# A change to a kernel

A Trainium2 kernel in Tile. Each change is traced through the code before it is run; then its result is given, and at the end why.

## The inputs

From the reference program:

~~~python
D_MODEL = 2048
BATCH = 1
SEQ = 512
DEPTH = 2
CHUNK = 64
N_META = 16
D_A = D_MODEL // 2
CONV_WIDTH = 31
H_B = 8
DH_B = D_MODEL // (2 * H_B)
D_C = D_MODEL // 8
H_IDX = 16
D_IDX = 64
TOPK_MAX = 256
Q_BLOCK = 128
N_BUCKETS = 32
MAX_DISTANCE = 128
D_MIX_EVEN = D_A + H_B * DH_B
EVEN_SPLITS = (D_A, D_A, D_A, H_B * DH_B, D_C, H_B * DH_B, H_IDX * D_IDX, D_IDX, H_IDX)
P_EVEN = sum(EVEN_SPLITS)
H_C = 16
DK_C = D_MODEL // H_C
DV_C = D_MODEL // H_C
D_REC = H_C * DK_C
N_EVEN = (DEPTH + 1) // 2
N_ODD = DEPTH // 2
RMS_EPS = 1e-6
LN_EPS = 1e-5
NEG_INF = -1e30
kernel_name = 'chunk_causal_hybrid_conv_dsa_hgrn2'
_drawn_inputs = setup_inputs
def setup_inputs(seed: int = 0) -> dict:
    key = jax.random.key(seed)
    ks = jax.random.split(key, 20)
    nrm = lambda k, shape, s: jax.random.normal(k, shape, jnp.float32) * s
    return {
        'x': nrm(ks[0], (BATCH, SEQ, D_MODEL), 1.0),
        'meta_tokens': nrm(ks[1], (N_META, D_MODEL), 1.0),
        'norm_gain': 1.0 + nrm(ks[2], (DEPTH, D_MODEL), 0.02),
        'final_norm_gain': 1.0 + nrm(ks[3], (D_MODEL,), 0.02),
        'rel_bias_table': nrm(ks[4], (N_BUCKETS, H_B), 0.5),
        'w_in_even': nrm(ks[5], (N_EVEN, D_MODEL, P_EVEN), D_MODEL ** -0.5),
        'conv_w': nrm(ks[6], (N_EVEN, CONV_WIDTH, D_A), CONV_WIDTH ** -0.5),
        'conv_b': nrm(ks[7], (N_EVEN, D_A), 0.01),
        'conv_ln_gain': 1.0 + nrm(ks[8], (N_EVEN, D_A), 0.02),
        'conv_ln_bias': nrm(ks[9], (N_EVEN, D_A), 0.01),
        'kv_norm_gain': 1.0 + nrm(ks[10], (N_EVEN, D_C), 0.02),
        'w_uk': nrm(ks[11], (N_EVEN, H_B, D_C, DH_B), D_C ** -0.5),
        'w_uv': nrm(ks[12], (N_EVEN, H_B, D_C, DH_B), D_C ** -0.5),
        'w_out_even': nrm(ks[13], (N_EVEN, D_MIX_EVEN, D_MODEL), D_MIX_EVEN ** -0.5),
        'w_in_odd': nrm(ks[14], (N_ODD, D_MODEL, 4 * D_REC), D_MODEL ** -0.5),
        'lb_logits': nrm(ks[15], (DEPTH, D_REC), 0.1),
        'rec_norm_gain': 1.0 + nrm(ks[16], (N_ODD, D_REC), 0.02),
        'w_out_odd': nrm(ks[17], (N_ODD, D_REC, D_MODEL), D_REC ** -0.5),
    }
def setup_inputs(seed=0):
    import zlib
    import numpy as np
    out = dict(_drawn_inputs(seed))
    spreads = {}
    factors = {'norm_gain': 2.893,
     'final_norm_gain': 8.64,
     'conv_b': 8.0,
     'conv_ln_gain': 31.73,
     'conv_ln_bias': 58.231,
     'kv_norm_gain': 8.0,
     'lb_logits': 8.0,
     'rec_norm_gain': 25.773}
    for name, (base, spread) in spreads.items():
        noise = np.random.default_rng([zlib.crc32(name.encode()), seed]).standard_normal(out[name].shape)
        drawn = base * np.exp(spread * noise) if base else spread * noise
        out[name] = __import__('jax').numpy.asarray(drawn.astype(out[name].dtype))
    for name, factor in factors.items():
        out[name] = (out[name] * factor).astype(out[name].dtype)
    return out
~~~

## The kernel

This version passes the check below. Parts that the changes do not touch are left out, as marked.

~~~python
import math
from contextlib import ExitStack
import numpy as np
import concourse.bass as bass
import concourse.bass_isa as bass_isa
import concourse.tile as tile
from concourse import mybir
from concourse._compat import with_exitstack
F32 = mybir.dt.float32
F32R = mybir.dt.float32r
F16 = mybir.dt.float16
U8 = mybir.dt.uint8
I32 = mybir.dt.int32
BF16 = mybir.dt.bfloat16
AF = mybir.ActivationFunctionType
OP = mybir.AluOpType
AX = mybir.AxisListType.X
SEQ = 512
NM = 16
T = SEQ + NM
HT = T // 2
D = 2048
KT = D // 128
HB = 8
NB = 4
# ... lines 26 to 48 left out
V_LB = V_LG + 8
V_KV = V_LB + 8
# ... lines 51 to 54 left out
S_KW, S_QI, S_C, S_GLU, S_GQ, S_GA = 0, 3, 1, 11, 27, 43
S_OE = 51
S_FQV = 67
S_G = S_FQV + 48
S_OO = S_G + 16
NS = S_OO + 16
@with_exitstack
def trunk_kernel(ctx: ExitStack, tc: tile.TileContext, x: bass.AP, w: bass.AP, wukv: bass.AP,
# ... lines 63 to 65 left out
    V, S, G, P, Q = nc.vector, nc.scalar, nc.gpsimd, nc.tensor, nc.sync
    def band(level):
        return tc.high_priority(level * 1000000)
    WGT, EVAC, SIDE, CONV = 5, 4, 3, 2
    consts = ctx.enter_context(tc.tile_pool(name="consts", bufs=1, side="left"))
    wpool = ctx.enter_context(tc.tile_pool(name="wpool", bufs=3, side="left"))
# ... lines 72 to 94 left out
    ones_c = ones_of(1.0 / 256, "ones_c")
    ones_a = ones_of(1.0 / 1024, "ones_a")
    ones_h = cst([128, 128], F32R, "ones_h")
    S.activation(ones_h, ones_c, AF.Copy, scale=2.0)
    eps_r = cst([128, 1], F32, "eps_r")
# ... lines 100 to 110 left out
    def col(c):
        return vec[:, c:c + 1]
    EXP = float(2 ** 23)
    queued = {}
    def all_sum(out, src, op=None):
        queued["G"] = G.partition_all_reduce(out, src, channels=128, reduce_op=op or bass_isa.ReduceOp.add)
    def half_exponent(u, total):
        V.tensor_scalar(u, total.bitcast(I32), 24, 23, op0=OP.logical_shift_right, op1=OP.logical_shift_left)
    def scale_from(total, name, pool=consts):
# ... lines 120 to 123 left out
        back = pool.tile([128, 1], F32, name=name + "b", bufs=1)
# ... lines 125 to 128 left out
    with band(WGT + 1):
        for i, (at, n) in enumerate(((V_G0, 16), (V_G1, 16), (V_LG, 8), (V_LB, 8), (V_KV, 2), (V_RG, 16))):
# ... lines 131 to 133 left out
        V.tensor_tensor(vmax, vmax, vmax, op=OP.mult)
# ... lines 135 to 138 left out
        for i, at in enumerate((V_G0, V_G1)):
            V.tensor_scalar(gains[:, i, :], vec[:, at:at + 16], xscale[i][0], None, op0=OP.mult)
    stat = cst([128, 3, 16], F32, "stat")
    with band(WGT + 1):
        V.memset(stat, 0.0)
    with band(CONV):
        V.tensor_scalar(vec[:, V_CW:V_CB], vec[:, V_CW:V_CB], 0.5, None, op0=OP.mult)
    def load_raw(s, pieces=1):
        w32 = wpool.tile([128, 2048], F32, name="w32", bufs=3)
        n = 2048 // pieces
        for i in range(pieces):
            queued["Q"] = Q.dma_start(w32[:, i * n:(i + 1) * n], w[s, :, i * n:(i + 1) * n])
        return w32
    def square_sum(src, ss):
        junk = wpool.tile([128, 2048], BF16, name="junk", bufs=1)
        S.activation(junk[:, :src.shape[-1]], src, AF.Square, accum_out=ss)
    def scales(total, back):
        u = wpool.tile([128, 1], I32, name="u", bufs=4)
        half_exponent(u, total)
        sc = wpool.tile([128, 1], I32, name="sc", bufs=4)
        V.tensor_scalar(sc, u, -1.0, 204 * EXP, op0=OP.mult, op1=OP.add)
        inv = wpool.tile([128, 1], I32, name="inv", bufs=4)
        V.tensor_scalar(inv, u, back, None, op0=OP.add)
        return sc.bitcast(F32), inv.bitcast(F32)
    def split_weights(src, sc):
        hi = wpool.tile([128, 1024], F16, name="wh", bufs=5)
        lo = wpool.tile([128, 1024], F16, name="wl", bufs=5)
        queued["S"] = S.activation(hi, src, AF.Identity, scale=sc)
        V.scalar_tensor_tensor(lo, src, sc, hi, op0=OP.mult, op1=OP.subtract)
# ... lines 168 to 178 stand in the diff
            known = scales(total, back)
        sc, inv = known
        halves = [split_weights(w32[:, 1024 * n:1024 * (n + 1)], sc) for n in range(2)]
        return [h[0] for h in halves], [h[1] for h in halves], inv
    flow, clock, tasks = [], [0.0], []
    def at(us, job):
        tasks.append((us, len(tasks), job))
    def catch_up(last=False):
        tasks.sort(key=lambda v: v[:2])
        while tasks and (last or tasks[0][0] < clock[0]):
            us, _, job = tasks.pop(0)
# ... lines 190 to 192 left out
            tasks.sort(key=lambda v: v[:2])
    def bank():
# ... lines 195 to 208 stand in the diff
                    kt = half * 8 + k
                    xh, xl = X[kt]
                    ws = slice(k * 128, k * 128 + 128)
                    if xh.shape[-1] == SEQ:
                        sl = slice(0, SEQ)
                    P.matmul(o, hi[half][:, ws], xh[:, sl], start=n == 0 and k == 0, stop=False)
                    P.matmul(o, hi[half][:, ws], xl[:, sl], start=False, stop=False)
                    mm = P.matmul(o, lo[half][:, ws], xh[:, sl], start=False, stop=n == 1 and k == 7)
                    clock[0] += 3 * o.shape[-1] / 2350
                    flow.append((clock[0], mm))
        return parts, inv
    def raw_stripes(X, gain, todo):
        jobs = []
        for w32, m, ring in todo:
            ring = [r or bank for r in ring]
            parts = [(r(), sl) for r, sl in zip(ring, columns(True))]
            jobs.append((w32, m, [(p[:, :sl.stop - sl.start], sl) for p, sl in parts]))
            with band(WGT):
# ... lines 227 to 230 left out
        for k in range(KT):
            for w32, m, parts in jobs:
                for o, sl in parts:
                    queued["P"] = P.matmul(o[:m], w32[:, k * 128:k * 128 + m], X[k][:, sl],
                                           start=k == 0, stop=k == KT - 1)
        return [parts for w32, m, parts in jobs]
    def put(dst, parts, inv):
        o = T - dst.shape[-1]
        for p, sl in parts:
            S.activation(dst[:, sl.start - o:sl.stop - o], p[:dst.shape[0]], AF.Identity, scale=inv)
    def evac(dst, parts, rstd):
        o = T - dst.shape[-1]
        for p, sl in parts:
            V.tensor_tensor(dst[:, sl.start - o:sl.stop - o], p[:dst.shape[0]], rstd[:dst.shape[0], sl],
                            op=OP.mult)
    def split_rounded(pool, src):
        xh = pool.tile([128, T], F32R, name="ch", bufs=2)
        xl = pool.tile([128, T], F32R, name="cl", bufs=2)
        S.activation(xh, src, AF.Identity)
        V.tensor_tensor(xl, src, xh.bitcast(F32), op=OP.subtract)
# ... lines 251 to 257 stand in the diff
        pieces = []
        step = HT if n == T else n
        for o in range(0, n, step):
            p = (ring[len(pieces)] or ps1)()
            for j, s in enumerate(src):
                P.matmul(p[:, :step], ones, s[:, o:o + step], start=j == 0, stop=j == len(src) - 1)
            pieces.append((p[:, :step], slice(o, o + step)))
        return pieces
    def rstd_from(pieces, dst, eps, tmp=None):
        for p, sl in pieces:
            S.activation(dst[:, sl], p, AF.Ln, bias=eps)
            done = S.activation(dst[:, sl], dst[:, sl], AF.Exp, scale=-0.5)
            if tmp is not None:
                t = tmp[:, sl]
                S.activation(t, dst[:, sl], AF.Square)
                V.scalar_tensor_tensor(t, p, eps, t, op0=OP.add, op1=OP.mult)
                S.activation(t, t, AF.Identity, scale=-0.5, bias=c15)
                V.tensor_tensor(dst[:, sl], dst[:, sl], t, op=OP.mult)
        return done
    bdram = dram.tile([HB, 16, BL], F32, name="bdram")
    mbd = dram.tile([HB, 128, T], F32, name="mbd")
    h1d = dram.tile([KT, 128, T], F32, name="h1d")
# ... lines 280 to 286 left out
    def waves(first, sums, at=0):
        steps = [sum_steps(first + 2 * p, first + 2 * p + 1, d, at) for p, d in enumerate(sums)]
        return [t for h in range(len(sums) + 5) for p in range(len(sums)) if 0 <= h - p < 6 for t in steps[p][h - p]]
    def send(todo, n, name="G"):
        with band(CONV), behind(name):
            for _ in range(min(n, len(todo))):
                dst, src, add = todo.pop(0)
                G.dma_start(dst, src, accum_op=OP.add if add else OP.bypass)
    xp = ctx.enter_context(tc.tile_pool(name="xp", bufs=KT, side="left"))
    r1 = tc.tile_pool(name="r1", bufs=2, side="left")
    E = r1.__enter__()
    ev = ExitStack()
    epools = {"es": E, "ek": E}
    def et(shape, dt, name, bufs):
        return epools[EROLE.get(name, "es")].tile(shape, dt, name=name, bufs=bufs)
    for role in ("ec", "ei", "em"):
        epools[role] = ev.enter_context(tc.tile_pool(name=role, bufs=2, side="right"))
    def wide(dt=F32):
        return E.tile([128, 2 * T], dt, name="pa", bufs=4)
    X0 = []
    xin = []
    wc = []
    with band(WGT + 1):
        for k in range(KT):
# ... lines 311 to 318 left out
            if k in (3, 10):
                wc.append(load_raw(S_C + k // 10))
            xin.append(hin)
    sums = []
    with band(EVAC):
        for k in range(KT):
            if k in {0:("acc",2),6:("acc",2),11:("L",5)}:
                acc0 = et([128, T], F32, *{0:("acc",2),6:("acc",2),11:("L",5)}[k])
                sums.append(acc0)
                S.activation(acc0, xin[k], AF.Square)
            else:
                sq = et([128, T], F32, "sq", 3)
                S.activation(sq, xin[k], AF.Square)
                V.tensor_tensor(acc0, acc0, sq, op=OP.add)
    rstd0 = et([128, T], F32, "rstd", 1)
    with band(EVAC):
        queued["S"] = rstd_from(mean_bcast(ones_d, sums, None, ring=(pso, ps1)), rstd0, eps_r)
    with band(WGT):
        for k in range(KT):
# ... lines 338 to 343 stand in the diff
                       ap=[[BL - 8, nq // 8], [-1, 8], [1, ns]])
    def wk(t):
        return NM + 128 * (t + 1)
    kw = et([128, T], F32, "qh", 2)
    ps, cps = raw_stripes(xin, V_G0, [(wkw, 80, (None, None)), (wc[0], 128, (ps1, ps1))])
    cps = [cps] + raw_stripes(xin, V_G0, [(wc[1], 128, (None, ps1))])
    with band(EVAC):
        evac(kw[:80], ps, rstd0)
    wiT = et([128, NB, NM], F32, "wiT", 1)
    with band(SIDE):
        p = ps1()
        with behind("P"):
# ... lines 356 to 360 left out
        G.dma_start(ki[:64], kw[:64])
        G.dma_start(ki[64:], kw[:64])
        kih = epools["ei"].tile([128, T], F32R, name="kih", bufs=1)
        kil = epools["ei"].tile([128, T], F32R, name="kil", bufs=1)
        S.activation(kih, ki, AF.Identity)
        V.tensor_tensor(kil[:64], ki[:64], kih[:64].bitcast(F32), op=OP.subtract)
        V.tensor_tensor(kil[64:], ki[64:], ki[64:], op=OP.subtract)
    back0 = xscale[0][1]
    half0 = cst([128, 1], F32, "half0")
    V.tensor_scalar(half0, back0, -EXP, None, op0=OP.add)
    cn = []
    csq = []
    for j in range(2):
        c = et([128, T], F32, "gb", 2)
        with band(EVAC):
            evac(c, cps[j], rstd0)
        with band(SIDE):
            sq = et([128, T], F32, "sq", 3)
            S.activation(sq, c, AF.Square)
        cn.append(c)
        csq.append(sq)
    with band(SIDE):
        mf = et([128, T], F32, "z", 8)
        G.dma_start(mf[:, :len(LEVELS) * 64], lmask)
# ... lines 385 to 388 left out
        G.dma_start(rt, relt)
        for o in range(0, BL, 352):
            oh = et([128, T], F32, "z", 8)
            G.dma_start(oh[:32, :352], onehot[:, o:o + 352])
            brow = et([128, T], F32, "z", 8)
            p = ps1()
            P.matmul(p[:HB, :352], rt, oh[:32, :352], start=True, stop=True)
# ... lines 396 to 407 stand in the diff
            w32 = wpool.tile([128, 2048], F32, name="w32", bufs=3)[:, :1024]
            Q.dma_start(w32, wukv[pr])
            hi = E.tile([128, 1024], F32R, name="uh", bufs=1)
            lo = E.tile([128, 1024], F32R, name="ul", bufs=1)
            S.activation(hi, w32, AF.Copy)
            V.tensor_tensor(lo, w32, hi.bitcast(F32), op=OP.subtract)
            ss = wpool.tile([128, 1], F32, name="ss", bufs=4)
            square_sum(w32[:, 512:], ss)
            all_sum(stat[:, 2, pr:pr + 1], ss)
        Ks = []
        for hh in range(2):
            Kh = et([128, T], F32, "Kh", 3)
            for half in range(2):
# ... lines 421 to 423 left out
                for k in range(2):
                    ws = slice((2 * hh + k) * 128, (2 * hh + k + 1) * 128)
                    for a, b in ((hi, 0), (hi, 1), (lo, 0)):
                        P.matmul(p[:, :HT], a[:, ws], CX[k][b][:, sl], start=n == 0, stop=n == 5)
                        n += 1
                S.activation(Kh[:, sl], p[:, :HT], AF.Copy, scale=128.0 ** -0.5)
            Ks.append(Kh)
        Vs = [et([128, 5, 128], F32, "Vt", 3) for _ in range(2)]
        for Vh in Vs:
            G.memset(Vh[:, 0, :], 0.0)
        for i, (s0, ns) in enumerate(blocks):
            p = ps1()
            n = 0
            for k in range(2):
                ws = slice(512 + k * 256, 512 + (k + 1) * 256)
                for a, b in ((hi, 0), (hi, 1), (lo, 0)):
                    P.matmul(p[:ns, :256], CX[k][b][:, s0:s0 + ns], a[:, ws], start=n == 0, stop=n == 5)
                    n += 1
            for hh in range(2):
                S.activation(Vs[hh][:ns, i, :], p[:ns, hh * 128:(hh + 1) * 128], AF.Copy)
        return Ks, Vs
    M = []
    for t in range(NB):
        m = et([128, wk(t)], F32, f"mask{t}", 1)
        with band(SIDE):
            G.memset(m, 0.0)
# ... lines 450 to 458 stand in the diff
        lo, up = slice(0, 64), slice(64, 128)
        with band(EVAC):
            for q, hi, lw, hf, other in ((qa, qa, ql, lo, up), (qb, ql, qb, up, lo)):
# ... lines 462 to 468 stand in the diff
            qs = slice(128 * t, 128 * (t + 1))
            with band(SIDE):
                for s0, s1 in (((0, W),) if W <= 512 else ((0, HT), (HT, W))):
                    p = ps1()
                    se = max(s1, s0 + 256)
                    P.matmul(p[:, :se - s0], q[:, qs], kih[:, s0:se], start=True, stop=False)
                    P.matmul(p[:, :se - s0], q[:, qs], kil[:, s0:se], start=False, stop=True)
                    r = et([128, T], F32, "sq", 3)
                    S.activation(r[:, :s1 - s0], p[:, :s1 - s0], AF.Relu)
                    V.scalar_tensor_tensor(M[t][:, s0:s1], r[:, :s1 - s0], wiT[:, t, h:h + 1],
# ... lines 479 to 485 stand in the diff
                m8 = et([128, 8], F32, "m8", 2)
                V.max(m8, M[t])
                V.match_replace(M[t], m8, M[t], TAKEN)
            V.tensor_scalar(M[t], M[t], -2e38, NEG, op0=OP.is_gt, op1=OP.mult)
            queued["K"] = V.memset(M[t][:64, wk(t) - 64:], NEG)
    def select_later(t):
        at(clock[0] + 9.0 + 2.4 * t, lambda: select(t))
    Z = []
    def glu(i):
        ps, inv = stripe(S_GLU + 2 * i, X0, half0)
        g = et([128, T], F32, "gt", 3)
# ... lines 497 to 505 stand in the diff
            put(v, ps, inv)
            V.memset(u[:, :CW - 1], 0.0)
# ... lines 508 to 510 left out
        with band(CONV), behind("K"):
            V.tensor_scalar(z, u[:, :T], col(V_CW + i * CW), col(V_CB + i), op0=OP.mult, op1=OP.add)
            for j in range(1, CW):
                V.scalar_tensor_tensor(z, u[:, j:j + T], col(V_CW + i * CW + j), z, op0=OP.mult, op1=OP.add)
        Z.append(z)
    def gate(s, name, keep=None, known=None):
        ps, inv = stripe(s, X0, back0, keep=keep, known=known)
        catch_up()
        dst = et([128, T], F32, name, 2)
        a = et([128, T], F32, "gt", 3)
        with band(EVAC):
            put(a, ps, inv)
            S.activation(dst, a, AF.Tanh, scale=0.5)
            V.scalar_tensor_tensor(dst, dst, 1.0, a, op0=OP.add, op1=OP.mult)
        return dst
    MB = []
    def attend(h, qh, gb, Kh, Vt):
        state = {}
        base = clock[0]
        def softmax(t, nq, q0, W):
            e = et([128, T], F32, "L", 5)
# ... lines 532 to 539 stand in the diff
            for i, (s0, s1) in enumerate(parts):
                p = ps1()
                P.matmul(p[:nq, :s1 - s0], qh[:, q0:q0 + nq], Kh[:, s0:s1], start=True, stop=True)
# ... lines 543 to 546 left out
            S.activation(L[:nq, :W], L[:nq, :W], AF.Exp, bias=st[:nq, i:i + 1], scale=-1.0,
                         accum_out=st[:nq, 2:3])
            V.reciprocal(st[:nq, 3:4], st[:nq, 2:3])
            S.activation(L[:nq, :W], L[:nq, :W], AF.Identity, scale=st[:nq, 3:4])
            return L
        def rows(t):
            with band(SIDE):
# ... lines 554 to 557 left out
        def turn(t):
            L = state[t]
            with band(SIDE):
# ... lines 561 to 565 left out
                else:
                    for j in range(t + 1):
                        P.transpose(p[:, j * 128:(j + 1) * 128], L[:, NM + 128 * j:NM + 128 * (j + 1)], ident)
                    S.activation(pt[:, 1:t + 2, :], p[:, :128 * (t + 1)], AF.Copy)
# ... lines 570 to 573 left out
        def values(t):
            pt = state[t]
            with band(SIDE):
# ... lines 577 to 592 left out
                else:
                    MB.append(mb)
        for t in range(NB + 1):
            start = base + ((3.0, 8.0, 13.0, 20.0, 22.0)[t] if h == 0 else 3.0 + 3.6 * t)
            at(start, lambda t=t: rows(t))
            at(start + 6.0, lambda t=t: turn(t))
            at(start + 8.5, lambda t=t: values(t))
    def head(h):
        def both():
            with band(SIDE):
                kv.append(keys_values(h // 2))
# ... lines 604 to 613 stand in the diff
        attend(h, qh, gb, kv[-1][0][h % 2], kv[-1][1][h % 2])
    kv = []
    gas = cst([128, 24], F32, "gas")
    gaq = cst([128, 4, 10], I32, "gaq")
# ... lines 618 to 620 left out
    def foreseen(sl, src):
        with band(EVAC):
            V.tensor_reduce(gasum[:, sl], src, axis=AX, op=OP.add)
            all_sum(gasum[:, sl], gasum[:, sl])
            half_exponent(gaq[:, 0, sl], gasum[:, sl])
            V.tensor_scalar(gaq[:, 1, sl], gaq[:, 0, sl], -1.0, 204 * EXP, op0=OP.mult, op1=OP.add)
    def foresee():
        with band(CONV), behind("S"):
            while seen:
                square_sum(*seen.pop(0))
            if left:
                s, n = left.pop(0)
                raw = wide()[:, :1024]
                S.dma_start(raw, w[s, :, 1024 * n:1024 * (n + 1)])
                seen.append((raw, gas[:, 23 - len(left):24 - len(left)]))
# ... lines 636 to 643 stand in the diff
    def layer_norm():
        def mean():
            with band(CONV):
                zs = et([128, T], F32, "acc", 2)
                V.tensor_tensor(zs, Z[0], Z[1], op=OP.add)
# ... lines 649 to 656 stand in the diff
                    if i == 0:
                        S.activation(vs_, Z[i], AF.Square)
                    else:
                        sq = et([128, T], F32, "sq", 3)
                        S.activation(sq, Z[i], AF.Square)
                        V.tensor_tensor(vs_, vs_, sq, op=OP.add)
# ... lines 663 to 669 stand in the diff
        at(clock[0] + 14.0, lambda: kept.append(mean()))
        at(clock[0] + 32.0, lambda: spread(kept[0]))
    def mix_scale():
        with band(SIDE):
# ... lines 674 to 677 left out
            sq = [vmax[:, i:i + 1] for i in range(6)]
            V.tensor_scalar(c[3], sq[2], 2048.0, None, op0=OP.mult)
            V.scalar_tensor_tensor(c[3], sq[3], 2.0, c[3], op0=OP.mult, op1=OP.add)
            V.tensor_tensor(c[3], c[3], c[0], op=OP.mult)
            V.scalar_tensor_tensor(c[4], c[2], 256.0, sq[4], op0=OP.mult, op1=OP.mult)
            V.tensor_tensor(c[4], c[4], c[1], op=OP.mult)
            V.tensor_tensor(c[3], c[3], c[4], op=OP.add)
            V.scalar_tensor_tensor(c[5], c[3], 16 * 2049.0, sq[0], op0=OP.mult, op1=OP.mult)
# ... lines 686 to 689 left out
    later = waves(S_OE, esum, 1024)
# ... lines 691 to 734 left out
    def mixed_forms(i):
        x, z = XA[i], MA[i]
        with band(SIDE):
# ... lines 738 to 742 left out
            if not parts:
                last = xp.tile([128, 2, T], F16, name="x", bufs=KT).rearrange("p a b -> p (a b)")
# ... lines 745 to 778 left out
    up = tc.tile_pool(name="up", bufs=2, side="right", reuse_waits="tile")
    U = up.__enter__()
# ... lines 781 to 784 left out
    oss = r2p.tile([128, 16, 2], F32, name="oss", bufs=1)
    raws = []
    def early_load(s):
        for o in (0, 1024):
            raw = ht([128, 1024], F32, "gw", 2)
            S.dma_start(raw, w[s, :, o:o + 1024])
            raws.append(raw)
    H1 = []
    HIN = []
    def residual0(name="h1", bufs=12):
        hin = U.tile([128, T], F32, name=name, bufs=bufs)
        G.dma_start(hin, x[len(HIN)])
        HIN.append(hin)
    with band(EVAC), behind("B7"):
# ... lines 799 to 806 left out
    def half_load(src):
# ... lines 808 to 810 left out
        t = spare.pop()
        Q.dma_start(t, src)
        return t
    def product(p, ws, xs, start=True, stop=True, resume=True):
        hi, lo = ws
        for k in range(8):
            sl = slice(k * 128, k * 128 + 128)
            xh, xl = xs[k]
            for i, (wt, xt) in enumerate(((hi, xh), (hi, xl), (lo, xh))):
                P.matmul(p, wt[:, sl], xt, start=start and k == i == 0, stop=stop and k == 7 and i == 2,
                         skip_group_check=stop and not start and resume)
# ... lines 822 to 828 stand in the diff
            done = S.activation(acc1, HIN[n], AF.Square)
        else:
            sq = U.tile([128, T], F32, name="sq1", bufs=2)
            done = S.activation(sq, HIN[n], AF.Square)
            V.tensor_tensor(acc1, acc1, sq, op=OP.add)
        S.dma_start(h1d[n], HIN[n])
    def fourth(src):
        t = U.tile([128, 1024], F32, name="w4", bufs=4)
        Q.dma_start(t, src)
        return t
    def pair_begin(p):
        w11, w12, w22 = w[S_OE + 2 * p, :, 1024:], w[S_OE + 2 * p, :, :1024], w[S_OE + 2 * p + 1, :, :1024]
        with band(WGT):
# ... lines 842 to 848 left out
            else:
                w12, w22 = fourth(w12), fourth(w22)
                ss = wpool.tile([128, 4], F32, name="ss4", bufs=2)
                with behind("S"):
                    for i, v in enumerate((w11, s1, w12, w22)):
                        square_sum(v, ss[:, i:i + 1])
# ... lines 855 to 860 left out
    def pair_corner(p, raw, scale, ring):
        sc, inv, ninv = scale
        with band(WGT):
            w11, s1 = split_weights(raw[0], sc), split_weights(raw[1], sc)
        with band(EVAC), behind("G"):
            while len(HIN) < min(KT, 2 * p + 4):
                residual0()
        ha, hb = HIN[2 * p], HIN[2 * p + 1]
        a, b, c = [ring()[:, :HT] for _ in range(3)]
        product(a, w11, x11)
        with band(EVAC):
            c1 = U.tile([128, T], F32, name="sq1", bufs=2)[:, :HT]
            S.activation(c1, a, AF.Identity, scale=inv)
# ... lines 874 to 877 left out
        with band(EVAC):
            add(hb[:, t2], c, ninv)
        return a, b, c
    def pair_rest(p, raw, scale, banks, following):
        sc, inv, ninv = scale
        a, b, c = banks
        d = esum[p]
        ha, hb = HIN[2 * p], HIN[2 * p + 1]
        with band(WGT):
            vs = [half_load(v) if p < 2 or i in (0, 2, 3) else v
                  for i, v in enumerate((d[1], raw[2], d[2], d[3], raw[3]))]
            s2, w12, s3 = [split_weights(v, sc) for v in vs[:3]]
        nxt = pair_begin(following) if following < 8 else None
        with band(WGT):
            s4, w22 = [split_weights(v, sc) for v in vs[3:]]
        for bank_, wt, xs, first, dst, scl in ((b, s2, u2, True, ha[:, t2], ninv), (a, w12, x21, False, ha[:, t1], inv),
                                               (b, s3, z3, False, hb[:, t2], inv), (c, s4, x22, False, ha[:, t2], inv),
# ... lines 895 to 902 stand in the diff
        return nxt
    mback = mxq[2]
# ... lines 905 to 910 left out
    begun = [pair_begin(0), pair_begin(1)]
    banks = [pair_corner(p, *begun[p], (bank, ps1)[p]) for p in range(2)]
# ... lines 913 to 919 stand in the diff
        wfz, wv = load_raw(S_FQV), load_raw(S_FQV + 2)
    ps0 = raw_stripes(H1, V_G1, [(wfz, 128, (None, None))])
    ps0 += raw_stripes(H1, V_G1, [(wv, 128, (ps1, ps1))])
    with band(EVAC):
        with tc.issue_after(done.ins):
            S.preload_act_table_set("natural_log_exp_and_others")
        rstd_from(mean_bcast(ones_d, [acc1], None), rstd1, eps_r)
    X1 = []
    with band(WGT):
        for n in range(KT):
            t = U.tile([128, 1024], F32, name="w4", bufs=4)[:, :T]
            V.tensor_tensor(t, H1[n], rstd1, op=OP.mult)
            X1.append(split(xp.tile([128, 2, T], F16, name="x", bufs=KT), t, gains[:, 1, n:n + 1]))
# ... lines 933 to 937 left out
    with band(SIDE):
        l0, l1 = vec[:, V_LL0:V_LL0 + 16], vec[:, V_LL1:V_LL1 + 16]
        lmx = ht([128, 16], F32, "lmx")
        V.tensor_tensor(lmx, l0, l1, op=OP.max)
        loglb = ht([128, 16], F32, "loglb")
        log1m = ht([128, 16], F32, "log1m")
        V.tensor_tensor(loglb, l1, lmx, op=OP.subtract)
        V.tensor_tensor(log1m, l0, lmx, op=OP.subtract)
# ... lines 946 to 949 left out
        V.tensor_tensor(le0, le0, le1, op=OP.add)
        S.activation(le0, le0, AF.Ln)
        V.tensor_tensor(loglb, loglb, le0, op=OP.subtract)
        V.tensor_tensor(log1m, log1m, le0, op=OP.subtract)
# ... lines 954 to 969 left out
        S.activation(hi, src, AF.Copy, scale=scale)
        V.scalar_tensor_tensor(lo, src, scale, hi, op0=OP.mult, op1=OP.subtract)
    def pairs(out, kh, kl, qh, ql):
        P.matmul(out, kh, qh, start=True, stop=False)
        P.matmul(out, kh, ql, start=False, stop=False)
        return P.matmul(out, kl, qh, start=False, stop=True)
    def rec_head(h, fz, q, v):
# ... lines 977 to 979 left out
        S.activation(a, a, AF.Exp, scale=-1.0)
        S.activation(a, a, AF.Ln, bias=1.0)
        b = ht([128, T], F32, "tb", 2)
        V.scalar_tensor_tensor(b, fz, 0.0, a, op0=OP.max, op1=OP.add)
        k = ht([128, T], F32, "k", 2)
        S.activation(k, b, AF.Exp, scale=-1.0, bias=log1m[:, hc])
        V.scalar_tensor_tensor(a, fz, 0.0, a, op0=OP.min, op1=OP.subtract)
# ... lines 987 to 991 left out
        S.activation(sg, sg, AF.Exp, scale=-1.0)
        S.activation(sg, sg, AF.Ln, bias=1.0)
        S.activation(sg, sg, AF.Exp, scale=-1.0)
        V.tensor_tensor(q, q, sg, op=OP.mult)
# ... lines 996 to 1004 left out
        A = ht([128, NB, 128], F32, "A", 2)
        kb, fb = k[:, NM:], f[:, NM:]
        def parts(slot, m, kall, q0):
            kh, kl, qh, ql = cur
# ... lines 1009 to 1011 left out
        def products():
            kh, kl, qh, ql = cur
            p = ps1()
            def slot(i):
                for j in range(NB):
                    ks, qs = slice(128 * j, 128 * (j + 1)), slice(64 * j, 64 * (j + 1))
                    last = pairs(p[:, 256 * i + 64 * j:256 * i + 64 * (j + 1)], kh[:, i, ks], kl[:, i, ks],
# ... lines 1019 to 1081 left out
        sq = ht([128, SEQ], F32, "sg", 2)
# ... lines 1083 to 1085 left out
        sl = ht([128, SEQ], F32R, "sl", 1)
        V.tensor_tensor(sl, sq, sh.bitcast(F32), op=OP.subtract)
# ... lines 1088 to 1090 left out
        P.matmul(p, ones_h, sl, start=False, stop=True)
        rstd_from([(p, slice(0, SEQ))], rs, eps_r)
        V.tensor_tensor(on, o, rs, op=OP.mult)
        ON.append(on)
    todo = waves(S_OO, osum)
    for h in range(16):
# ... lines 1097 to 1103 left out
        for dst, i in ((fz, 0), (q, 1), (v, 2)):
            if h or i == 1:
                ps, inv = stripe(S_FQV + 3 * h + i, X1, back1, wide=i != 1)
# ... lines 1107 to 1132 left out
    with band(SIDE):
        for c in range(2):
            square_sum(raws.pop(0), gss[:, 15, c:c + 1])
        gsum = ht([128, 16], F32, "gsum")
        V.tensor_reduce(gsum, gss, axis=AX, op=OP.add)
        all_sum(gstat, gsum)
        gu = ht([128, 16], I32, "gu")
        half_exponent(gu, gstat)
        gsc = ht([128, 16], I32, "gsc")
        V.tensor_scalar(gsc, gu, -1.0, 204 * EXP, op0=OP.mult, op1=OP.add)
        ginv = ht([128, 16], I32, "ginv")
        V.tensor_scalar(ginv, gu, back1, None, op0=OP.add)
# ... lines 1145 to 1149 left out
        oscale, oback = scale_from(gs[:, 0:1], "mo")
        V.tensor_scalar(gs[:, 1:2], oscale, 0.5, None, op0=OP.mult)
    def group(i):
        xa, xb = ON[i], ON[8 + i]
        t1, t2 = slice(0, HS), slice(HS, SEQ)
        with band(SIDE):
# ... lines 1156 to 1158 left out
            V.tensor_tensor(xa[:, t2], xa[:, t2], xb[:, t2], op=OP.subtract)
            V.tensor_tensor(xb[:, t2], xb[:, t2], xa[:, t1], op=OP.add)
            V.tensor_tensor(xb[:, t1], xb[:, t1], xb[:, t2], op=OP.subtract)
            FA[i] = split(form_slot(SLOTS[2 * i]), xa, gs[:, 1:2])
            FB[i] = split(form_slot(SLOTS[2 * i + 1]), xb, gs[:, 1:2])
    oq = ht([128, 5, 8], F32, "oq")
    osc, oinv, oninv = oq[:, 2, :].bitcast(I32), oq[:, 3, :].bitcast(I32), oq[:, 4, :]
    def pair_scales(c):
        sl = slice(4 * c, 4 * c + 4)
        with band(EVAC):
            V.tensor_reduce(oq[:, 0, sl], oss[:, 8 * c:8 * c + 8, :].rearrange("p (a b) c -> p a (b c)", b=2),
                            axis=AX, op=OP.add)
            all_sum(oq[:, 1, sl], oq[:, 0, sl])
            u = ht([128, 4], I32, "ou", 2)
            half_exponent(u, oq[:, 1, sl])
# ... lines 1174 to 1180 stand in the diff
            hc = slice(h, h + 1)
            ps, inv = stripe(S_G + h, X1, back1, wide=False, known=(gsc[:, hc], ginv[:, hc]))
            g = ht([128, T], F32, "ta", 2)
            th = ht([128, T], F32, "tb", 2)
            with band(EVAC):
                put(g[:, :SEQ], ps, inv)
                S.activation(th[:, :SEQ], g[:, :SEQ], AF.Tanh, scale=0.5)
                V.scalar_tensor_tensor(g[:, :SEQ], th[:, :SEQ], 1.0, g[:, :SEQ], op0=OP.add, op1=OP.mult)
# ... lines 1189 to 1202 stand in the diff
    H2 = [None] * KT
    def add_square(n, sl, gain=True):
        h2 = H2[n]
        if n == 0:
            S.activation(acc2[:, sl], h2[:, sl], AF.Square)
            sq = None
        else:
            sq = ht([128, SEQ], F32, "q", 2)
            last = S.activation(sq[:, sl], h2[:, sl], AF.Square)
            if n < KT - 1:
                V.tensor_tensor(acc2[:, sl], acc2[:, sl], sq[:, sl], op=OP.add)
        S.activation(h2[:, sl], h2[:, sl], AF.Identity, scale=col(V_GF + n))
        return (sq, last) if n == KT - 1 else None
    def residual(n):
        H2[n] = xp.tile([128, SEQ], F32, name="x", bufs=KT)
        G.dma_start(H2[n], h1d[n, :, NM:])
    def pair_weights(p):
        sa, sb, d = S_OO + 2 * p, S_OO + 2 * p + 1, osum[p]
        with band(WGT):
            return [split_weights(half_load(v), osc[:, p:p + 1])
# ... lines 1223 to 1226 left out
    def pair_stripes(n):
        p = n // 2
        w11, s1, s2, w12, s3, s4, w22 = pair_weights(p)
        inv, ninv = oinv[:, p:p + 1], oninv[:, p:p + 1]
        with band(EVAC):
# ... lines 1232 to 1236 left out
        with band(EVAC):
            c1 = ht([128, T], F32, "ta", 2)[:, :HS]
            S.activation(c1, a, AF.Identity, scale=inv)
# ... lines 1240 to 1243 left out
        with band(EVAC):
            add(hb[:, t2], c, ninv)
        product(b, s2, u2)
        with band(EVAC):
            add(ha[:, t2], b, ninv)
        product(a, w12, x21, start=False)
        with band(EVAC):
            add(ha[:, t1], a, inv)
        product(b, s3, z3, start=False)
        with band(EVAC):
            add(hb[:, t2], b, inv)
        product(c, s4, x22, start=False)
        with band(EVAC):
# ... lines 1257 to 1259 left out
        with band(EVAC):
            add(hb[:, t1], b, inv)
# ... lines 1262 to 1267 stand in the diff
        W = {n: load(S_OO + n, oback, known=(osc[:, 7:8], oinv[:, 7:8])) for n in (KT - 2, KT - 1)}
    for c in range(2):
        tk = slice(c * HS, (c + 1) * HS)
        for n in (KT - 2, KT - 1):
            p = bank()[:, :HS]
            hi, lo, inv = W[n]
            for half in range(2):
                product(p, (hi[half], lo[half]), cut(MO[8 * half:8 * half + 8], tk), half == 0, half == 1, False)
            with band(EVAC):
                V.scalar_tensor_tensor(H2[n][:, tk], p, inv, H2[n][:, tk], op0=OP.mult, op1=OP.add)
                got = add_square(n, tk)
        with band(EVAC):
            sq, last = got
            if c == 0:
                with tc.issue_after(last.ins):
# ... lines 1283 to 1285 left out
            P.matmul(p, ones_d, sq[:, tk], start=False, stop=True)
            rs = ht([128, SEQ], F32, "rs", 1)
            S.activation(rs[:, tk], p, AF.Ln, bias=eps_r)
            rsp = ps1()[:, :HS]
            S.activation(rsp, rs[:, tk], AF.Exp, scale=-0.5)
        with band(EVAC if c else SIDE):
            at = 0
# ... lines 1293 to 1311 left out
def _layout(inputs):
# ... lines 1313 to 1318 left out
    at = 0
# ... lines 1320 to 1326 left out
    order = [("kw", 0)] + [("c", j) for j in range(2)] + [("qi", j) for j in range(8)]
# ... lines 1328 to 1364 left out
def kernel(**inputs):
# ... lines 1366 to 1371 left out
    for name in _ORDER:
        arrays[f"in_{name}_dram"] = lay[name]
        args.append(nc.dram_tensor(f"in_{name}_dram", lay[name].shape,
                                   mybir.dt.from_np(lay[name].dtype), kind="ExternalInput").ap())
    args.append(nc.dram_tensor("out_0_dram", (KT, 128, SEQ), F32, kind="ExternalOutput").ap())
# ... lines 1377 to 1381 left out
~~~

## The check

Each version is built for the chip and then run in the instruction-level simulator with its race detector on. The run must end, and the outputs must be finite and agree with the reference within bounds. A version can fail by a data race, a semaphore race, a deadlock, NaN or inf, wrong values, a read of memory that it has not written, or a refusal by the build. The simulator fills memory that was never written with NaN and refuses most reads of bytes that still belong to an earlier tile. Tile gives a tile its slot at its first write; tiles of one tag take their slots in the order in which the code first writes them, while other ready work may be reordered; a deadlock over slots is found when the kernel is built.

## Change 1, to the kernel above

~~~diff
--- before.py
+++ after.py
@@ -168,11 +168,11 @@
         return hi, lo
     def behind(name):
         return tc.issue_after(queued[name].ins) if name in queued else ExitStack()
-    def load(s, back, keep=None, known=None):
+    def load(s, back, keep=None, known=None, early="S"):
         w32 = load_raw(s)
         if known is None:
             ss = wpool.tile([128, 1], F32, name="ss", bufs=4)
-            with behind("S"):
+            with behind("S"), behind(early):
                 square_sum(w32, ss)
             total = wpool.tile([128, 1], F32, name="tot", bufs=4) if keep is None else keep
             all_sum(total, ss)
@@ -195,14 +195,15 @@
         return main_ps.tile([128, 512], F32, name="mps", bufs=3)
     def columns(wide):
         return (slice(0, HT), slice(HT, T)) if wide else (slice(NM, T),)
-    def stripe(s, X, back, wide=True, order=(0, 1), ring=None, keep=None, known=None):
+    def stripe(s, X, back, wide=True, order=(0, 1), ring=None, keep=None, known=None, early="S"):
         catch_up()
         cols = columns(wide)
         ring = [r or bank for r in ring or (None, None)]
         parts = [(r(), sl) for r, sl in zip(ring, cols)]
         parts = [(p[:, :sl.stop - sl.start], sl) for p, sl in parts]
-        with band(WGT):
-            hi, lo, inv = load(s, back, keep, known)
+        with band(WGT), behind("V"):
+            hi, lo, inv = load(s, back, keep, known, early)
+        queued.pop("V", None)
         for n, half in enumerate(order):
             for o, sl in parts:
                 for k in range(8):
@@ -251,7 +252,7 @@
         return xh, xl
     def split(pair, src, scale):
         xh, xl = pair[:, 0, :], pair[:, 1, :]
-        S.activation(xh, src, AF.Identity, scale=scale)
+        queued["A"] = S.activation(xh, src, AF.Identity, scale=scale)
         V.scalar_tensor_tensor(xl, src, scale, xh, op0=OP.mult, op1=OP.subtract)
         return xh, xl
     def mean_bcast(ones, src, tmp, n=T, ring=(None, None)):
@@ -338,6 +339,7 @@
             t = et([128, T], F32, "sq", 3)
             V.tensor_tensor(t, xin[k], rstd0, op=OP.mult)
             X0.append(split(xp.tile([128, 2, T], F16, name="x", bufs=KT), t, gains[:, 0, k:k + 1]))
+        queued["X0"] = queued["A"]
     def bias_rows(h, q0, nq, s0, ns):
         return bass.AP(tensor=bdram.tensor,
                        offset=bdram.offset + h * 16 * BL + s0 - q0 + BOFF,
@@ -396,12 +398,15 @@
             S.activation(brow[:HB, :352], p[:HB, :352], AF.Copy)
             G.dma_start(bdram[:, :, o:o + 352], brow[:HB, None, :352].to_broadcast([HB, 16, 352]))
     CX = []
-    with band(SIDE):
-        rc = et([128, T], F32, "acc", 2)
-        rstd_from(mean_bcast(ones_c, csq, None), rc, eps_r, et([128, T], F32, "sq", 3))
-        for j in range(2):
-            V.scalar_tensor_tensor(cn[j], cn[j], col(V_KV + j), rc, op0=OP.mult, op1=OP.mult)
-            CX.append(split_rounded(E, cn[j]))
+    def latent():
+        with band(EVAC):
+            rc = et([128, T], F32, "acc", 2)
+            rstd_from(mean_bcast(ones_c, csq, None), rc, eps_r, et([128, T], F32, "sq", 3))
+        with band(SIDE):
+            for j in range(2):
+                V.scalar_tensor_tensor(cn[j], cn[j], col(V_KV + j), rc, op0=OP.mult, op1=OP.mult)
+                CX.append(split_rounded(E, cn[j]))
+    at(6.0, latent)
     blocks = [(0, NM)] + [(NM + 128 * b, 128) for b in range(NB)]
     def keys_values(pr):
         with band(WGT):
@@ -450,9 +455,8 @@
             G.memset(m[:64, wk(t) - 64:], NEG)
         M.append(m)
     def scores(j):
-        ps, inv = stripe(S_QI + j, X0, back0, wide=False)
+        ps, inv = stripe(S_QI + j, X0, back0, wide=False, early="X0" if j == 0 else "S")
         catch_up()
-        send(later, 2)
         qab = E.tile([128, 2 * SEQ], F32R, name=("uh", "ul")[j % 2], bufs=1)
         qa, qb = qab[:, :SEQ], qab[:, SEQ:]
         ql = wide(F32R)[:, :SEQ]
@@ -462,7 +466,9 @@
                 S.activation(hi[hf], ps[0][0][hf], AF.Identity, scale=inv[hf])
                 V.scalar_tensor_tensor(lw[hf], ps[0][0][hf], inv[hf], hi[hf].bitcast(F32),
                                        op0=OP.mult, op1=OP.subtract)
-                G.dma_start(q[other], ql[hf])
+                queued["X"] = G.dma_start(q[other], ql[hf])
+        if j:
+            send(later, 2, "X")
         def dots(t, hh):
             h, W = 2 * j + hh, wk(t)
             q = (qa, qb)[hh]
@@ -479,7 +485,7 @@
                                            M[t][:, s0:s1], op0=OP.mult, op1=OP.add)
         for t in range(NB):
             for hh in range(2):
-                at(clock[0] + 7.0 + 1.2 * (2 * t + hh), lambda t=t, hh=hh: dots(t, hh))
+                at(clock[0] + (7.0 if j else 14.0) + 1.2 * (2 * t + hh), lambda t=t, hh=hh: dots(t, hh))
     def select(t):
         with band(SIDE):
             for _ in range(TOPK // 8):
@@ -497,9 +503,9 @@
         with band(EVAC):
             for p, sl in ps:
                 S.activation(g[:, sl], p, AF.Tanh, scale=inv)
-        aside(i > 2)
+        aside(2 if i else 0, i > 2)
         ps, inv = stripe(S_GLU + 2 * i + 1, X0, back0)
-        aside(i > 2)
+        aside(2 if i else 0, i > 2)
         v = et([128, T], F32, "gt", 3)
         u = et([128, CW - 1 + T], F32, "u", 2)
         with band(EVAC):
@@ -532,8 +538,6 @@
             queued[f"B{h}"] = G.dma_start(e[:nq, :W], bias_rows(h, q0, nq, 0, W))
             if t < NB:
                 queued["B"] = G.dma_start(e[:, :W], M[t], accum_op=OP.add)
-                if h >= 6:
-                    send(later, 1, "B")
             L = e
             st = et([128, 4], F32, "st", 3)
             parts = ((0, W),) if W <= 512 else ((0, HT), (HT, W))
@@ -604,10 +608,10 @@
         if h % 2 == 0:
             at(clock[0] + 10.0, both)
         gb = gate(S_GQ + 2 * h, "gb", stat[:, 1, h:h + 1])
-        aside(True)
+        aside(1, True)
         ps, inv = stripe(S_GQ + 2 * h + 1, X0, back0)
         catch_up()
-        aside(True)
+        aside(1, True)
         qh = et([128, T], F32, "qh", 2)
         with band(EVAC):
             put(qh, ps, inv)
@@ -636,8 +640,8 @@
         if len(left) == 7:
             foreseen(slice(0, 8), gas[:, :16].rearrange("p (a b) -> p a b", b=2))
             V.tensor_scalar(gaq[:, 2, :8], gaq[:, 0, :8], back0, None, op0=OP.add)
-    def aside(late):
-        send(later, 1 if late else 2)
+    def aside(n, late):
+        send(later, n)
         if late:
             foresee()
     rz = None
@@ -649,8 +653,9 @@
                 for i in range(2, 8):
                     V.tensor_tensor(zs, zs, Z[i], op=OP.add)
                 mu = et([128, T], F32, "acc", 2)
-                for p, sl in mean_bcast(ones_a, [zs], None):
-                    S.activation(mu[:, sl], p, AF.Copy)
+                with band(EVAC):
+                    for p, sl in mean_bcast(ones_a, [zs], None):
+                        S.activation(mu[:, sl], p, AF.Copy)
                 vs_ = et([128, T], F32, "acc", 2)
                 for i in range(8):
                     V.tensor_tensor(Z[i], Z[i], mu, op=OP.subtract)
@@ -663,7 +668,7 @@
             return vs_
         def spread(vs_):
             nonlocal rz
-            with band(CONV):
+            with band(EVAC):
                 rz = et([128, T], F32, "acc", 2)
                 rstd_from(mean_bcast(ones_a, [vs_], None), rz, eps_l)
         kept = []
@@ -822,7 +827,7 @@
     def cut(X, sl):
         return [(xh[:, sl], xl[:, sl]) for xh, xl in X]
     def add(dst, p, scale):
-        V.scalar_tensor_tensor(dst, p, scale, dst, op0=OP.mult, op1=OP.add)
+        return V.scalar_tensor_tensor(dst, p, scale, dst, op0=OP.mult, op1=OP.add)
     def first_square(n):
         nonlocal done
         if n == 0:
@@ -895,8 +900,9 @@
                                                (b, w22, z4, False, hb[:, t1], inv)):
             product(bank_, wt, xs, start=first)
             with band(EVAC):
-                add(dst, bank_, scl)
+                last = add(dst, bank_, scl)
                 if wt is s4:
+                    queued["V"] = last
                     first_square(2 * p)
                 elif wt is w22:
                     first_square(2 * p + 1)
@@ -913,7 +919,7 @@
     for p in range(8):
         if p > 1:
             banks.append(pair_corner(p, *begun[p], bank))
-        nxt = pair_rest(p, *begun[p], banks[p], p + 2 if p == 0 else p + 1 if p > 1 else 8)
+        nxt = pair_rest(p, *begun[p], banks[p], p + 1 if p else 8)
         if nxt:
             begun.append(nxt)
     with band(WGT):
@@ -1174,7 +1180,16 @@
             V.tensor_scalar(osc[:, sl], u, -1.0, 204 * EXP, op0=OP.mult, op1=OP.add)
             V.tensor_scalar(oinv[:, sl], u, oback, None, op0=OP.add)
             V.tensor_scalar(oninv[:, sl], oinv[:, sl].bitcast(F32), -1.0, None, op0=OP.mult)
-    ahead = 1
+    ahead = 0
+    def early_square():
+        nonlocal ahead
+        for c in range(2):
+            square_sum(raws.pop(0), oss[:, ahead, c:c + 1])
+        ahead += 1
+        if ahead < KT:
+            early_load(S_OO + ahead)
+        if ahead % 8 == 0:
+            pair_scales(ahead // 16)
     early_load(S_OO)
     for i in range(8):
         for h in (i, 8 + i):
@@ -1189,14 +1204,8 @@
             with band(SIDE):
                 V.scalar_tensor_tensor(ON[h], ON[h], col(V_RG + h), g[:, :SEQ], op0=OP.mult, op1=OP.mult)
             with band(CONV), behind("S"):
-                if raws:
-                    for c in range(2):
-                        square_sum(raws.pop(0), oss[:, ahead - 1, c:c + 1])
-                if ahead < KT:
-                    early_load(S_OO + ahead)
-                ahead += 1
-            if ahead in (9, 17):
-                pair_scales(ahead // 16)
+                if h not in (0, 8) or i:
+                    early_square()
         group(i)
     osc, oinv = osc.bitcast(F32), oinv.bitcast(F32)
     acc2 = ht([128, SEQ], F32, "sg", 2)
@@ -1262,6 +1271,9 @@
             add_square(n + 1, slice(0, SEQ))
     for n in range(0, KT - 2, 2):
         pair_stripes(n)
+        if ahead < KT:
+            with band(CONV), behind("S"):
+                early_square()
     with band(WGT):
         for n in (KT - 2, KT - 1):
             residual(n)
~~~

### Trace

1. The hunks in order.
 - `load` gains `early`; the weight square sum gets a second issue edge.
 - `stripe` passes `early`, wraps the load in `behind("V")`, and pops "V".
 - `split` records `queued["A"]`; after the X0 loop `queued["X0"]` takes it.
 - The CX block becomes `latent()`, queued by `at(6.0, latent)`. Tags: acc, sq, gb, ch, cl.
 - `scores` drops `send(later, 2)` before qab and sends behind "X" when j is nonzero. Its first dots move from 7 to 14 us.
 - `glu` and `softmax` get new send counts; `aside` takes its count as an argument, and `head` passes 1, as before.
 - Layer-norm `mean` and `spread` go to band EVAC.
 - `add` returns its instruction, and `pair_rest` stores `queued["V"]`.
 - The `following` argument becomes `p + 1 if p else 8`.
 - `ahead` starts at 0 and `early_square` is added. It runs in 14 of the 16 gate trips, then after `pair_stripes` while `ahead < KT`. It touches raws (tag gw, 2 slots), oss, and oq through `pair_scales`.

2. `early`. For `scores(0)`, `behind("X0")` puts the ScalarE square behind the last X0 split. That split is traced earlier and needs xin, rstd0 and gains, none of which comes from this stripe's weights. The edge points backwards in trace order, and the split waits for nothing from this stripe, so no cycle arises. Elsewhere the second edge is the same "S" instruction again.

3. `behind("V")`. The key is missing at every stripe of the even layer, so the block is an empty `ExitStack`. After `pair_rest(7)` it names an add on VectorE. The first later stripe is `S_FQV + 1` (`if h or i == 1`), and its VectorE splits follow that add. The add depends on products of pair 7 only. The edge closes, and the key is then popped.

4. `latent`. Are CX and its tags there in time? `glu(0)` comes first and calls `stripe`, whose catch_up sees clock 0 and runs nothing. Sixteen k-steps over both column parts add 3*528/2350 = 0.67 us each, giving 10.8. The catch_up at the start of its second stripe finds 6.0 < 10.8 and runs `latent`. `keys_values` is queued only from heads at `clock[0] + 10.0`, and tasks are sorted by time, so CX has both entries by then. Among "sq" tiles, csq holds two of three and the temporary takes the third. The first dots, which want "sq" again, are queued at 46.0. The gb tiles stay live until `latent`, and the next "gb" comes from `gate`, later. This closes.

5. Sends. The old total at the printed sites was 8*2 + 3*4 + 5*2 + 8*2 + 2*5 = 64 chances. The new total at those sites is 7*2 + 7*4 + 8*2 = 58. The length of `later` depends on `sum_steps` and on the size of `esum`, and any drain may stand in lines 691 to 734; both are left out. Whether 58 is enough cannot be decided from the printed lines, so nothing is taken from it. "X" is a GpSimd DMA and `send` issues on GpSimd, after it, so the edge is backwards.

6. `pair_rest` chain. `begun` starts with pairs 0 and 1. At p=0 the argument is 8 and nothing begins. At p=1 pair 2 is appended, at p=2 pair 3, at p=6 pair 7, and at p=7 it is 8. `begun[p]` exists before each `pair_corner(p)`: index 2 is appended at the end of trip 1. No index is missed. `half_load` pops its tiles from `spare`, whose construction is left out.

7. `early_square` counts. `h not in (0, 8) or i` is false only at i=0 for h=0 and h=8. So 14 calls follow, and `ahead` runs 0 to 14.
 - First call: raws hold stripe 0, go to `oss[:, 0]`, ahead becomes 1, and stripe 1 is loaded.
 - Eighth call: writes `oss[:, 7]`, ahead becomes 8, and `pair_scales(0)` fills columns 0:4.
 - Fourteenth call: writes `oss[:, 13]` and loads stripe 14.
 - After `pair_stripes(0)`: `oss[:, 14]`, then stripe 15 is loaded.
 - After `pair_stripes(2)`: `oss[:, 15]`, ahead becomes 16, and `pair_scales(1)` fills columns 4:8.
 - `pair_stripes(8)` is the first user of column 4, two pairs later, so the column is written before it is read. `oss` is complete for both halves.

8. What does `pair_scales(1)` write now, given that it moved past a rebinding? The names begin as `osc, oinv, oninv = oq[:, 2, :].bitcast(I32), oq[:, 3, :].bitcast(I32), oq[:, 4, :]`. After the gate loop the unchanged line `osc, oinv = osc.bitcast(F32), oinv.bitcast(F32)` rebinds them in the enclosing function. `pair_scales` reads `osc` and `oinv` as closure names, so it sees whatever is bound when it is called. Formerly both calls were inside the gate loop, at ahead 9 and 17. Now call 1 comes after the rebinding.

9. The consequence in numbers. `V.tensor_scalar(osc[:, sl], u, -1.0, 204 * EXP, op0=OP.mult, op1=OP.add)` computes in fp32 (the Trainium skill's VectorE page: FP32 internal, integer operands converted). With an int32 output, the number 204*2^23 - u is stored as an integer, and its bits read as fp32 are a power of two. With an fp32 output, the number itself is stored as a float. For w_out_odd (spread 0.022, pair total about 128*4096*0.00049 = 256, exponent field 135), u comes from shifting right 24 and left 23: 67*2^23. The stored scale is 137*2^23 = 1.15e9 instead of 2^10. `oinv` likewise holds a number near 1e9 instead of a small power of two.

10. Does anything hide this? `pair_weights(4)` calls `split_weights(half_load(v), osc[:, p:p + 1])`. The F16 `hi` is 0.022 * 1.15e9 = 2.5e7, against a float16 maximum of 65504, so it becomes inf. `lo` is a finite number minus inf, which is inf of the opposite sign. The products `hi*xh` and `lo*xh` meet in one PSUM sum, giving inf - inf = NaN. Pairs 4 to 6 and the last two stripes (`known=(osc[:, 7:8], ...)`) all use these columns. Even with a saturating conversion, the values would be badly wrong.

11. Could the build refuse the float output? An int32 input with an fp32 output is an ordinary conversion on VectorE, and `oninv` is already written as F32. In that call `oinv[:, sl].bitcast(F32)` is an F32 to F32 bitcast, which has equal size. `nonlocal ahead` names a variable of the enclosing function. Nothing here stops the build.

12. Band changes in layer norm alter priority only; mu is still written by the same engine before `V.tensor_tensor(Z[i], Z[i], mu...)`, and Tile tracks that dependency.

13. Weighing. The late call to `pair_scales(1)` through rebound float views is certain on every schedule, and it sends float16 weights to inf. The open send count of step 5 is only possible. The forecast is inf or NaN, met first in the weight split of output pair 4. Finite wrong values are the weaker alternative, should the conversion saturate.

Verdict before the run: it produces NaN or inf (chance of passing: 3 in 100).

### Result

The version produced NaN or inf.

~~~text
NonfiniteError: wh_22202 has 130812 nonfinite elements, 99.8016357421875%
~~~

## Trying a fix

Steps 8 to 10 found it: `wh_22202` is the float16 `wh` tile of `split_weights`. At scale 137*2^23 only weights below about 5.7e-5 stay finite, matching 130812 of 131072 elements. The repair must let `pair_scales` store through I32 views of `oq` at any call time.

~~~diff
--- before.py
+++ after.py
@@ -1178,7 +1178,7 @@
             u = ht([128, 4], I32, "ou", 2)
             half_exponent(u, oq[:, 1, sl])
-            V.tensor_scalar(osc[:, sl], u, -1.0, 204 * EXP, op0=OP.mult, op1=OP.add)
-            V.tensor_scalar(oinv[:, sl], u, oback, None, op0=OP.add)
-            V.tensor_scalar(oninv[:, sl], oinv[:, sl].bitcast(F32), -1.0, None, op0=OP.mult)
+            V.tensor_scalar(oq[:, 2, sl].bitcast(I32), u, -1.0, 204 * EXP, op0=OP.mult, op1=OP.add)
+            V.tensor_scalar(oq[:, 3, sl].bitcast(I32), u, oback, None, op0=OP.add)
+            V.tensor_scalar(oq[:, 4, sl], oq[:, 3, sl], -1.0, None, op0=OP.mult)
     ahead = 0
     def early_square():
~~~

Both calls now store integers into rows 2 and 3 of `oq`, whatever `osc` and `oinv` are bound to, and the later float views read those bits as powers of two. Columns 4 to 7 are filled before `pair_stripes(8)`. No tile or instruction is added. What remains is a fault that the inf hid, mainly the smaller count of sends against the unprinted length of `later`, whose unsent work would give wrong values. Chance of passing: 85 in 100.

The patched version passed the check.

The run confirms that integer stores on both calls of `pair_scales` end the overflow, and that all outputs agree within bounds; the patched version was not run on a chip. The patch cures the fault, adds no order and gives up no part of the change. The rebinding of `osc` and `oinv` still stands, and no printed line after it needs the int32 views any more. The change's other hunks passed together, so none is proven alone.

## Why change 1 failed

The rule that decides the case is in the code: a closure name is looked up at call time, and the output dtype follows the view bound then. The Trainium skill's VectorE page adds that integer operands are converted and compute is FP32, so only an int32 output keeps the integer whose bits are the power of two. Before the change both calls of `pair_scales` ran in the gate loop, above the rebinding; that order alone protected the stores. A chip would get the same wrong scale (not run).

The trace in hindsight. Step 8 decided it, and steps 9 and 10 gave the mechanism that the message confirms.

Step 5 is false: "2*5" and "= 64 chances". The softmax send stood under `if t < NB`, so it is 2*4 = 8 and the old total at the printed sites is 62; the new 58 is right for them. Step 3's "depends on products of pair 7 only" is false: the add also reads the residual in `dst` and the scale `inv`. Step 1's "Layer-norm `mean`" going to EVAC is too wide: only its broadcast and copy into `mu` move.

Steps 4, 5 and 6 leaned on left-out lines: call order, the length of `later`, and `spare`. The patched version keeps the new send counts and passes, so the doubt whether the sends suffice is settled for the simulator. The float-output doubt of step 11 is settled too: the failing version was built.

To carry over. When a change moves a call of a helper, check every closure name it uses for a rebinding between the old and new call places, above all a bitcast that alters the dtype in which VectorE stores.
